# A change to a kernel

A Trainium2 kernel in raw Bass. Each change is traced through the code before it is run; then its result is given, and at the end why.

## The inputs

From the reference program:

~~~python
D_MODEL = 1024
BATCH = 1
SEQ = 1024
DEPTH = 2
N_MIXERS = 4
BLOCK = 128
CONV_K = 4
ROPE_THETA = 10000.0
EPS = 1e-6
LN_EPS = 1e-5
DEEPNORM_ALPHA = (2 * DEPTH) ** 0.25
DEEPNORM_BETA = (8 * DEPTH) ** -0.25
GDN_HEADS = 8
GDN_DK = 128
GDN_DV = 128
GDN_CHUNK = 64
GDN_QK = GDN_HEADS * GDN_DK
GDN_V = GDN_HEADS * GDN_DV
GDN_CONV = 2 * GDN_QK + GDN_V
GDN_IN = GDN_CONV + GDN_V + 2 * GDN_HEADS
SWA_HEADS = 16
SWA_KV_HEADS = 2
SWA_HD = 64
SWA_WINDOW = 128
SWA_Q = SWA_HEADS * SWA_HD
SWA_KV = SWA_KV_HEADS * SWA_HD
SWA_IN = SWA_Q + 2 * SWA_KV + SWA_Q
FOX_HEADS = 16
FOX_HD = 64
FOX_W = FOX_HEADS * FOX_HD
FOX_IN = 4 * FOX_W + FOX_HEADS
MLSTM_HEADS = 8
MLSTM_DQK = 64
MLSTM_DV = 128
MLSTM_CHUNK = 64
MLSTM_QKW = MLSTM_HEADS * MLSTM_DQK
MLSTM_V = MLSTM_HEADS * MLSTM_DV
MLSTM_IN = 2 * MLSTM_QKW + 3 * MLSTM_V + 2 * MLSTM_HEADS
kernel_name = "hybrid_interleaved_gdn_swa_fox_mlstm"
~~~

The reference program's inputs, by name, type and shape:

~~~text
x: float32 [1, 1024, 1024]
a_w_in: float32 [1, 1024, 4112]
a_conv: float32 [1, 4, 3072]
a_a_log: float32 [1, 8]
a_dt_bias: float32 [1, 8]
a_norm_g: float32 [1, 128]
a_w_out: float32 [1, 1024, 1024]
b_w_in: float32 [1, 1024, 2304]
b_sinks: float32 [1, 16]
b_w_out: float32 [1, 1024, 1024]
c_w_in: float32 [0, 1024, 4112]
c_f_bias: float32 [0, 16]
c_q_norm: float32 [0, 64]
c_k_norm: float32 [0, 64]
c_w_out: float32 [0, 1024, 1024]
d_w_in: float32 [0, 1024, 4112]
d_conv: float32 [0, 4, 1024]
d_gate_bias: float32 [0, 16]
d_norm_g: float32 [0, 128]
d_w_out: float32 [0, 1024, 1024]
ln_g: float32 [2, 1024]
ln_b: float32 [2, 1024]
~~~

## The kernel

This version passes the check below. Parts that the changes do not touch are left out, as marked.

~~~python
from contextlib import ExitStack
import numpy as np
import concourse.bass as bass
from concourse import mybir
F32 = mybir.dt.float32
F32R = mybir.dt.float32r
I32 = mybir.dt.int32
ALU = mybir.AluOpType
ACT = mybir.ActivationFunctionType
P = 128
SEQ = 1024
DM = 1024
NT = SEQ // P
NK = DM // P
HALF = 512
# ... lines 16 to 18 left out
NEG = -1e30
GH = 8
CONV_K = 4
QKV_TILES = 3 * GH
# ... lines 23 to 26 left out
SH = 16
HD = 64
KVH = 2
SWA_Z0 = 1280
SCALE = HD ** -0.5
UNITS = SH // 4 * NT
# ... lines 33 to 41 stand in the diff
STEP = 3
SCORE_BANKS = (5, 6, 7, 5)
SPAN = 6 * GROUP
# ... lines 45 to 81 left out
FIRST = 2 * GROUP + 7 * STEP
GATE_FROM = 18
GATE_SPLIT = 10
# ... lines 85 to 90 stand in the diff
    return i == 1 and t == NT - 1
def slices_before(n, refill):
    if n < 2:
# ... lines 94 to 97 left out
def plan(at, lag):
# ... lines 99 to 127 left out
class Link:
    def __init__(self, eng, sem):
        self.eng, self.sem, self.n = eng, sem, 0
    def next(self, ins):
        ins.then_inc(self.sem, 1)
        self.n += 1
    def wait(self):
        self.eng.wait_ge(self.sem, self.n)
def hybrid_trunk(nc, x, a_w_in, a_conv, a_a_log, a_dt_bias, a_norm_g, a_w_out, b_w_in, b_sinks, b_w_out,
                 ln_g, ln_b, rope_cos, rope_sin, out):
    wa = a_w_in[0]
    wb = b_w_in[0]
    w_out = [a_w_out[0], b_w_out[0]]
    blocks_in = nc.dram_tensor("blocks_in", [2, NT * 4, 32, 32], F32).ap()
# ... lines 142 to 147 stand in the diff
        def sem(name):
            return ctx.enter_context(nc.semaphore(name))
        taken = [0]
        def sbuf(stack, name, shape, dt=F32):
            taken[0] += -(-4 * int(np.prod(shape[1:])) // 32) * 32
            return stack.enter_context(nc.sbuf_tensor(name, shape, dt))
        ps = ctx.enter_context(nc.psum_tensor("ps", [P, 8, HALF], F32))
# ... lines 155 to 157 left out
        ident = sbuf(ctx, "ident", [P, P])
# ... lines 159 to 206 left out
        xr, uT = [[rows[i // 6].rearrange("p (c j) -> p c j", c=NT) for i in range(GH)] for rows in (low_rows, low_cols)]
        st.close()
        taken[0] = 0
        st = ExitStack()
# ... lines 211 to 226 stand in the diff
        sinr = sbuf(stp, "sinr", [P, NT, HD])
        rot = sbuf(stp, "rot", [P, 2, HALF])
        stp.close()
        taken[0] = after_projection
        stz = ExitStack()
        z_hi, z_lo = [None] * 2, [None] * 2
# ... lines 233 to 242 stand in the diff
        z_lo[0] = sbuf(stz, "z_lo0", [P, NK, P], F32R)
# ... lines 244 to 252 stand in the diff
        taken[0] = 0
        st = ExitStack()
        lng = sbuf(st, "lng", [P, DM])
        lnb = sbuf(st, "lnb", [P, DM])
        xres = sbuf(st, "xres", [P, 2, DM])
        yr = sbuf(st, "yr", [P, 2, DM])
        kv_hi = sbuf(st, "kv_hi", [P, NK, 2 * P], F32R)
        wo_hi, wo_lo = [None] * NK, [None] * NK
        for k in range(1, 5):
            wo_hi[k] = sbuf(st, f"wo_hi{k}", [P, DM], F32R)
        early = ExitStack()
        wo_early = sbuf(early, "wo_early", [P, DM])
        early.close()
        taken[0] -= 4 * DM
# ... lines 267 to 374 left out
        q_c = sem("q_const")
# ... lines 376 to 383 left out
        q_group = sem("q_group")
# ... lines 385 to 388 left out
        q_val = sem("q_val")
        z_rawd = sem("z_rawd")
        z_his = sem("z_his")
        z_los = sem("z_los")
        z_group = sem("z_group")
        z_th = sem("z_th")
        z_t = sem("z_t")
        s_s = sem("s_s")
        z_slice = sem("z_slice")
# ... lines 398 to 417 stand in the diff
        block = ctx.enter_context(nc.Block())
        def bank_free(eng, g):
            if g < QKV_GROUPS:
# ... lines 421 to 426 left out
        def _(sp):
# ... lines 428 to 470 left out
            def out_stage(i):
                s = L[i]
                for k in range(NK):
# ... lines 474 to 476 left out
                    if i == 1 and k == 0:
                        sp.wait_ge(z_los, NK)
                    if i == 1 and k == 1:
                        sp.wait_ge(z_group, 2 * (NK - 1))
# ... lines 481 to 489 left out
                for t in range(NT):
# ... lines 491 to 502 left out
                    else:
                        parts = 2 if last_tile(i, t) else 1
                        for n in range(parts):
                            cut = slice(DM // parts * n, DM // parts * (n + 1))
# ... lines 507 to 512 left out
            sp.dma_start(sinks[:, :], b_sinks[0].partition_broadcast(P)).then_inc(q_small, 16)
            sp.wait_ge(q_kvlo, 2)
            for n in range(SLICES):
                if n >= 2:
                    sp.wait_ge(q_lo, n - 1)
# ... lines 518 to 527 stand in the diff
                sp.wait_ge(L[1]["o"][j], 16 * (NT // 2 + j))
        @block.gpsimd
        def _(pool):
            steps = Link(pool, s_const)
            steps.next(pool.memset(ident[:, :], 0.0))
            steps.next(pool.memset(tri, 1.0))
            steps.next(pool.memset(w_raw[:, :, 16:P], 0.0))
            steps.next(pool.memset(xs[:, 0, 0:CONV_K - 1], 0.0))
            steps.wait()
            steps.next(pool.affine_select(out=ident[:, :], in_=ident[:, :], compare_op=ALU.not_equal, fill=1.0,
                                          base=0, pattern=[[-1, P]], channel_multiplier=1))
            steps.next(pool.affine_select(out=tri, in_=tri, compare_op=ALU.is_ge, fill=0.0,
                                          base=0, pattern=[[1, P]], channel_multiplier=-1))
# ... lines 541 to 543 left out
            def mask_decay(h):
                pool.wait_ge(s_gcb, 16 * (h + 1))
                pool.affine_select(out=decay[:, :, :], in_=decay[:, :, :], compare_op=ALU.is_ge, fill=NEG,
                                   base=0, pattern=[[0, NT], [1, P]], channel_multiplier=-1).then_inc(s_mask, 1)
# ... lines 548 to 560 left out
            for h in range(GH):
# ... lines 562 to 564 left out
                inner.wait()
                for g in range(4):
                    inner.next(pool.memset(flat[32 * g:32 * g + 32, g:256:36], 1.0))
                inner.wait()
                pool.wait_ge(s_pb, 64 * (h + 1))
                for m in range(31):
                    w, rows = 31 - m, m // 4 + 1
                    part = rank1[:, 0:rows * w].rearrange("p (a b) -> p a b", a=rows)
                    inner.next(pool.tensor_tensor(part, inverse[:, 0:rows, m:m + 1].broadcast_to([P, rows, w]),
                                                  blocks[:, m:m + 1, m + 1:32].broadcast_to([P, rows, w]), ALU.mult))
                    inner.wait()
                    last = pool.tensor_tensor(inverse[:, 0:rows, m + 1:32], inverse[:, 0:rows, m + 1:32], part, ALU.add)
                    if m < 30:
                        inner.next(last)
                        inner.wait()
# ... lines 580 to 585 left out
                    scale_output(h - 1)
            scale_output(GH - 1)
# ... lines 588 to 610 stand in the diff
            def project_input_gates(b, k0):
                for k in range(k0, k0 + NK // 2):
# ... lines 613 to 660 left out
            rows = CONV_K * QKV_TILES
            pe.transpose(ps[:, 2, 0:rows], conv_rows, ident[0:rows, 0:rows]).then_inc(s_ctr, 1)
# ... lines 663 to 706 left out
            def scores(h, pair):
# ... lines 708 to 717 left out
                for i in range(2):
                    cut = slice((2 * pair + i) * P, (2 * pair + i + 1) * P)
                    at = 2 * P * i
# ... lines 721 to 869 left out
            def project_tokens(n):
                for k in range(NK):
                    mm = project_step(n, k)
                mm.then_inc(q_group, 1)
# ... lines 874 to 906 left out
            def turn_tokens(n):
# ... lines 908 to 912 left out
                for c in range(2 if n < NT else 4):
                    mm = pe.transpose(ps[:, TURN_BANKS[n], c * P:(c + 1) * P], qr[:, n % 2, c * P:(c + 1) * P], ident[:, :])
                mm.then_inc(q_tr, 1)
            last = 2 * NT - 1
            for n in range(2, 3 * NT):
                if n == last - 1:
                    for k in range(NK):
                        for m in (n, last):
                            mm = project_step(m, k)
                            if k == NK - 1:
                                mm.then_inc(q_group, 1)
                        if k < NK - 1:
                            mm.then_inc(q_slice, 1)
# ... lines 926 to 942 stand in the diff
                if third == 0:
                    pe.wait_ge(z_los, j + 1)
                    if g:
                        pe.wait_ge(z_t, g)
                for i in range(8 * third, 8 * third + 8):
                    k, q = i // PASSES, i % PASSES
                    lhs = (z_hi, z_hi, z_lo)[q][j % 2]
                    rhs = (act_hi, act_lo, act_hi)[q]
                    mm = pe.matmul(ps[:, GATE_BANK, :], lhs[:, k, :], rhs[:, k, HALF * b:HALF * (b + 1)],
                                   start=(i == 0), stop=(i == GROUP - 1))
                    if i == GROUP - 1:
# ... lines 954 to 979 stand in the diff
            logits(1)
            turn_tokens(3 * NT - 2)
# ... lines 982 to 984 left out
            project_gate(0, 2)
            logits(2)
# ... lines 987 to 994 stand in the diff
                values(2 * k + 1)
# ... lines 996 to 1008 stand in the diff
            out_pair(1, 1)
            out_stage(1)
        @block.scalar
        def _(act):
# ... lines 1013 to 1021 left out
            def high(w):
# ... lines 1023 to 1025 left out
                act.activation(w_hi[w % 2][:, :, :], w_raw[:, :, :], ACT.Copy).then_inc(s_whi, 1)
# ... lines 1027 to 1029 left out
            for n in range(2 * NT):
                if n == 2:
                    act.wait_ge(s_wraw, 16)
                    act.activation(w_hi[1][:, :, 0:16], w_raw[:, :, 0:16], ACT.Copy).then_inc(s_whi, 1)
# ... lines 1034 to 1041 left out
                act.activation(act_hi[:, 4 * b:4 * b + 4, t * P:(t + 1) * P],
                               ps[:, 4 + n % 4, :].rearrange("p (k q) -> p k q", k=4), ACT.Copy).then_inc(s_xhi, 1)
# ... lines 1044 to 1047 left out
            def evacuate(g):
                b = g % 2
                act.wait_ge(s_group, g + 1)
                if g >= QKV_GROUPS:
# ... lines 1052 to 1055 left out
                    act.activation(th[:, :], ps[:, b, :], ACT.Tanh, scale=0.5).then_inc(s_zth, 1)
# ... lines 1057 to 1070 left out
                act.activation(xs[:, b, CONV_K - 1:], ps[:, b, :], ACT.Copy).then_inc(s_evac, 1)
# ... lines 1072 to 1082 left out
            act.activation(gt[:, 4], gt[:, 0], ACT.Exp).then_inc(s_ga, 1)
            act.wait_ge(s_gd, 2)
            own.next(act.activation(gt[:, 5], gt[:, 3], ACT.Exp))
            own.wait()
            act.activation(gt[:, 6], gt[:, 5], ACT.Ln, bias=1.0).then_inc(s_ga, 1)
            act.activation(bias2[:, 1, :], bias2[:, 1, :], ACT.Exp).then_inc(s_ga, 1)
# ... lines 1089 to 1092 left out
            act.activation(sc["exp"][:, :, :], sc["gc"][:, :, :], ACT.Exp).then_inc(s_ga, 1)
            act.activation(sc["kdec"][:, :, :], gt[:, 1], ACT.Exp).then_inc(s_ga, 1)
            act.activation(sc["elast"][:, :, :], gt[:, 0], ACT.Exp).then_inc(s_ga, 1)
            def sums(h, bank, out_sum, ready, done):
                for i in range(2):
                    act.wait_ge(ready, 2 * h + i + 1)
                    for c in range(4 * i, 4 * i + 4):
                        cut = ps[:, bank[i], (c - 4 * i) * P:(c - 4 * i + 1) * P]
                        act.activation(cut, cut, ACT.Square, accum_out=sc[out_sum][:, h, c:c + 1]).then_inc(done, 1)
# ... lines 1102 to 1107 left out
            def high_out(i, k):
# ... lines 1109 to 1114 left out
                else:
                    act.wait_ge(z_slice, min(k + 1, NK - 1))
                    if k == NK - 1:
                        act.wait_ge(z_group, 2 * NK)
                    act.wait_ge(s_bg, k + 1)
                act.activation(act_hi[:, k, :], (tok, bT)[i][:, k, :], ACT.Copy).then_inc(L[i]["ohi"], 1)
            def high_wo(i, k):
# ... lines 1122 to 1127 stand in the diff
            for kind, a, b in ACT_PLAN:
                h, r = a, a
                if kind == "WO":
# ... lines 1131 to 1164 left out
                elif kind == "L" and b == 0:
# ... lines 1166 to 1168 left out
                    act.activation(uT[r][96:128, :, 0:32], src[96:128], ACT.Copy).then_inc(s_ut, 1)
                elif kind == "L" and b == 2:
                    act.wait_ge(s_lv, 4 * r + 3)
                    act.activation(uT[r][64:128, :, :], ps[64:128, 5, :].rearrange("p (c j) -> p c j", c=NT),
                                   ACT.Copy).then_inc(s_ut, 1)
# ... lines 1174 to 1183 left out
            def out_stage(i):
# ... lines 1185 to 1197 left out
                for t in range(NT):
                    if i == 0 and t in (5, 7):
                        b = t // 2 - 2
                        act.wait_ge(q_kvraw, 16 * (b + 1))
                        act.activation(kv_hi[:, 4 * b:4 * b + 4, :], kv_raw[:, :, :], ACT.Copy).then_inc(q_kvhi, 1)
# ... lines 1203 to 1209 left out
            def high_gate(j):
                act.wait_ge(z_rawd, 16 * (j + 1))
                if j >= 2:
                    act.wait_ge(z_group, 2 * (j - 1))
                act.activation(z_hi[j % 2][:, :, :], z_raw[:, :, :], ACT.Copy).then_inc(z_his, 1)
            def high_slice(n):
# ... lines 1216 to 1218 left out
                act.activation(ws_hi[:, n % WR, :], ws_raw[:, n % 2, :], ACT.Copy).then_inc(q_hi, 1)
            for n in range(3 * NT):
                bl, t = n // NT, n % NT
                for m in slices_before(n, 12):
                    high_slice(m)
                if n == GATE_FROM:
# ... lines 1225 to 1231 stand in the diff
                                   ps[:, TURN_BANKS[n], 0:256].rearrange("p (a q) -> p a q", a=2), ACT.Copy)\
# ... lines 1233 to 1257 stand in the diff
                    act.wait_ge(z_t, g)
                act.activation(zt[:, :], ps[:, GATE_BANK, :], ACT.Tanh, scale=0.5).then_inc(z_th, 1)
            exponentials(0)
            exponentials(1)
# ... lines 1262 to 1269 stand in the diff
                    high_out(1, 0)
# ... lines 1271 to 1282 stand in the diff
        def _(dve):
            own = Link(dve, s_dve)
            def low(w):
                dve.wait_ge(s_whi, w + 2)
                dve.tensor_tensor(w_lo[w % 2][:, :, :], w_raw[:, :, :], w_hi[w % 2][:, :, :].bitcast(F32),
                                  ALU.subtract).then_inc(s_wlo, 1)
            for n in range(2 * NT):
                if n == 2:
                    dve.wait_ge(s_whi, 1)
                    dve.tensor_tensor(w_hi[1][:, :, 16:32], w_raw[:, :, 0:16], w_hi[1][:, :, 0:16].bitcast(F32),
                                      ALU.subtract).then_inc(s_wlo, 1)
# ... lines 1294 to 1298 left out
                dve.tensor_tensor(act_lo[cut], ps[:, 4 + n % 4, :].rearrange("p (k q) -> p k q", k=4),
                                  act_hi[cut].bitcast(F32), ALU.subtract).then_inc(s_xlo, 1)
            dve.wait_ge(s_ctr, 1)
            dve.tensor_scalar(convw[:, :, :], ps[:, 2, 0:CONV_K * QKV_TILES].rearrange("p (k w) -> p k w", k=CONV_K),
                              0.5, None, ALU.mult).then_inc(s_cw, 1)
            dve.wait_ge(s_crow, 64)
            own.next(dve.tensor_scalar(norm_g[:, :], norm_g[:, :], 0.5, None, ALU.mult))
            def piece(g, k):
                w, b = g // 2, g % 2
                if g >= QKV_GROUPS:
                    zacc = xs[:, b, CONV_K - 1:]
                    z = g - QKV_GROUPS
                    if k == 0:
# ... lines 1312 to 1315 left out
                        dve.scalar_tensor_tensor(zacc, th[:, :], 1.0, ps[:, b, :], ALU.add, ALU.mult).then_inc(s_zt, 1)
# ... lines 1317 to 1325 left out
                if k < CONV_K - 1:
# ... lines 1327 to 1330 left out
                    else:
                        own.wait()
                    ins = dve.scalar_tensor_tensor(conv[b], xs[:, b, k:k + HALF], convw[:, k, tile:tile + 1], conv[b],
                                                   ALU.mult, ALU.add)
                    if k == CONV_K - 2:
                        ins.then_inc(s_tap, 1)
# ... lines 1337 to 1430 left out
            for kind, a, b in DVE_PLAN:
# ... lines 1432 to 1464 left out
                elif kind == "R" and h >= 0:
                    dve.wait_ge(s_sso, NT * (h + 1))
                    own.wait()
                    dve.scalar_tensor_tensor(sc["sso"][:, h, :], sc["sso"][:, h, :], 1.0 / P,
                                             sc["aq"][:, h, :], ALU.mult, ALU.add).then_inc(s_of, 1)
                elif kind == "OS":
                    dve.wait_ge(s_fs, h + 1)
                    dve.reciprocal(sc["aq"][:, h, :], sc["sso"][:, h, :]).then_inc(s_orec, 1)
# ... lines 1473 to 1492 left out
                elif kind == "RE" and b >= 1:
# ... lines 1494 to 1496 left out
                    dve.scalar_tensor_tensor(resid[:, :].rearrange("p (a i) -> p a i", a=4),
                                             ps[:, 2, 0:P].rearrange("p (a i) -> p a i", a=4), sc["nexp"][:, r, b:b + 1],
                                             v_tok[r % 2][:, :, b, :], ALU.mult, ALU.add).then_inc(s_resid, 1)
                elif kind == "ST" and b < NT - 1:
# ... lines 1501 to 1503 left out
                    else:
                        dve.wait_ge(s_state, 7 * r + b)
                        dve.scalar_tensor_tensor(state[:, :], state[:, :], sc["elast"][:, r, b:b + 1],
                                                 ps[:, 4, 0:P], ALU.mult, ALU.add).then_inc(s_state, 1)
                elif kind == "OA":
# ... lines 1509 to 1511 left out
                            dve.wait_ge(s_ot, 2 * r)
                        dve.tensor_copy(o_tok[:, 0, :], ps[:, 3, P:2 * P]).then_inc(s_o, 1)
                    else:
# ... lines 1515 to 1528 stand in the diff
                s = L[i]
                own = Link(dve, s["dve"])
# ... lines 1531 to 1537 left out
                def low_x(t):
                    for b in range(2):
                        n = 2 * t + b
                        dve.wait_ge(s["xhi"], n + 1)
                        cut = (slice(None), slice(4 * b, 4 * b + 4), slice(t * P, (t + 1) * P))
                        dve.tensor_tensor(act_lo[cut], ps[:, 4 + (n + 2) % 4, :].rearrange("p (k q) -> p k q", k=4),
                                          act_hi[cut].bitcast(F32), ALU.subtract).then_inc(s["xlo"], 1)
                dve.wait_ge(s["params"], 32)
                for t in range(NT):
                    if i == 0 and t in (5, 7):
# ... lines 1548 to 1550 left out
                        dve.tensor_tensor(kv_lo[:, 4 * b:4 * b + 4, :], kv_raw[:, :, :],
                                          kv_hi[:, 4 * b:4 * b + 4, :].bitcast(F32), ALU.subtract).then_inc(q_kvlo, 1)
# ... lines 1553 to 1561 left out
                    for half in range(2):
# ... lines 1563 to 1565 left out
                        dve.scalar_tensor_tensor(yr[:, q, cut], x_old[:, cut], ALPHA, ps[:, OUT_BANKS[t] + half, :],
                                                 ALU.mult, ALU.add).then_inc(s["yev"], 1)
                        dve.wait_ge(s["yev"], 2 * t + half + 1)
                        own.next(dve.bn_stats(stats[:, q, half, :], yr[:, q, cut]))
                    own.wait()
                    own.next(dve.bn_aggr(mv[:, q, 0:2], stats[:, q, :, :].rearrange("p a b -> p (a b)")))
                    own.wait()
                    dve.tensor_scalar(mv[:, q, 2:3], mv[:, q, 1:2], LN_EPS, None, ALU.add).then_inc(s["st"], 1)
# ... lines 1574 to 1580 left out
                    own.wait()
                    for cut in cuts:
                        dve.scalar_tensor_tensor(dst[:, cut], yr[:, q, cut], mv[:, q, 3:4], lnb[:, cut],
                                                 ALU.mult, ALU.add).then_inc(s["ln"], 1)
# ... lines 1585 to 1590 left out
            def low_slice(n):
                dve.wait_ge(q_hi, n + 1)
                dve.tensor_tensor(ws_lo[:, n % WR, :], ws_raw[:, n % 2, :], ws_hi[:, n % WR, :].bitcast(F32),
                                  ALU.subtract).then_inc(q_lo, 1)
            dve.wait_ge(q_small, 48)
            for n in range(3 * NT):
# ... lines 1597 to 1599 left out
                dve.wait_ge(q_group, n + 1)
# ... lines 1601 to 1604 left out
                bank = TOKEN_BANKS[n % 4]
# ... lines 1606 to 1609 left out
                lo_sin = sinr[:, t:t + 1, 0:HD // 2].broadcast_to([P, heads, HD // 2])
                hi_sin = sinr[:, t:t + 1, HD // 2:HD].broadcast_to([P, heads, HD // 2])
                if n:
                    dve.wait_ge(q_rope, n)
                own.next(dve.tensor_tensor(a, src, cs, ALU.mult))
                own.next(dve.tensor_tensor(b[:, :, 0:HD // 2], src[:, :, HD // 2:HD], lo_sin, ALU.mult))
                own.next(dve.tensor_tensor(b[:, :, HD // 2:HD], src[:, :, 0:HD // 2], hi_sin, ALU.mult))
                own.wait()
                if bl == 0:
                    dst = qr[:, n % 2, 0:2 * w].rearrange("p (h e d) -> p h e d", h=KVH, e=2)
                    twice = [P, KVH, 2, HD]
                    dve.tensor_tensor(dst, a.unsqueeze(2).broadcast_to(twice), b.unsqueeze(2).broadcast_to(twice),
                                      ALU.add).then_inc(q_rope, 1)
# ... lines 1623 to 1663 stand in the diff
                if j >= 3:
# ... lines 1665 to 1694 stand in the diff
            low_out(1, 2)
            out_stage(1)
# ... lines 1697 to 1719 left out
~~~

## The check

Each version is built for the chip and then run in the instruction-level simulator with its race detector on. The run must end, and the outputs must be finite and agree with the reference within bounds. A version can fail by a data race, a semaphore race, a deadlock, NaN or inf, wrong values, a read of memory that it has not written, or a refusal by the build. The simulator fills memory that was never written with NaN and refuses most reads of bytes that still belong to an earlier tile.

## Change 1, to the kernel above

~~~diff
--- before.py
+++ after.py
@@ -33,9 +33,10 @@
 WR = 9
 SLICES = 2 * NK
 TOKEN_BANKS = (0, 1, 6, 7)
-LOGIT_BANKS = (1, 3)
-GATE_BANK, VALUE_BANK, PROB_BANK = 0, 5, 6
-TURN_BANKS = [2 + n % 2 for n in range(3 * NT - 3)] + [VALUE_BANK, VALUE_BANK, PROB_BANK]
+BAND = 5
+WIDE = 32 * BAND
+GATE_BANK, VALUE_BANK = 0, 5
+TURN_BANKS = [2 + n % 2 for n in range(3 * NT - 3)] + [5, 5, 6]
 PAIRS = UNITS // 2
 PASSES = 3
 GROUP = NK * PASSES
@@ -85,6 +86,14 @@
 OUT_BANKS = (0, 2, 4, 0, 2, 0, 2, 0)
 EARLY, EARLY_OUT = (3, 2), (3, 3)
 OUT_SLOT = ((0, 1, 2, 0, 1, 0, 1, 3), (0, 1, 2, 0, 1, 2, 0, 1))
+def unit(v):
+    k = v // 2
+    x = (k + v) % 2
+    return k, x, k // 4, 2 * (k % 4) + x
+def place(k, x):
+    return 2 * k + (k + x) % 2
+def last_rows_bank(k):
+    return 4 if k == PAIRS - 1 else 1 + 2 * ((k + 1) % 2)
 def last_use(i, k):
     return max(m for m in range(k) if OUT_SLOT[i][m] == OUT_SLOT[i][k])
 def last_tile(i, t):
@@ -142,6 +151,7 @@
     gc_rows = nc.dram_tensor("gc_rows", [16, HALF], F32).ap()
     gc_heads = gc_rows.rearrange("(h a) (c j) -> h (a c) j", a=2, c=4)
     blocks_out = nc.dram_tensor("blocks_out", [2, NT * 4, 32, 32], F32).ap()
+    v_rows_out = nc.dram_tensor("v_rows_out", [NT, P, P], F32).ap()
     v_turn = nc.dram_tensor("v_turn", [2, P, SEQ], F32).ap()
     ctx = ExitStack()
     with ctx:
@@ -211,16 +221,17 @@
         bT = sbuf(st, "bT", [P, NK, SEQ])
         st1 = ExitStack()
         kd = sbuf(st1, "kd", [P, 2, P + SEQ])
-        vv = sbuf(st1, "vv", [P, 1 + NT, P])
-        window = sbuf(st1, "window", [P, P])
+        edges = sbuf(st1, "edges", [P, 2, 32])
+        first_band = sbuf(st1, "first_band", [P, WIDE])
         sinks = sbuf(st1, "sinks", [P, SH])
-        neg_sinks = sbuf(st1, "neg_sinks", [P, SH])
         after_projection = taken[0]
         raw_at = 4 * (NK + 2 * (NK - 1)) * DM + 512
         stp = ExitStack()
         ws_hi = sbuf(stp, "ws_hi", [P, WR, HALF], F32R)
         ws_lo = sbuf(stp, "ws_lo", [P, WR, HALF], F32R)
         qr = sbuf(stp, "qr", [P, 2, HALF])
+        vv = sbuf(stp, "vv", [P, NT, P])
+        corner = sbuf(stp, "corner", [P, 2, P])
         room = sbuf(stp, "room", [P, (spare_at - taken[0]) // 4])
         kv_lo = sbuf(stp, "kv_lo", [P, NK, 2 * P], F32R)
         cosr = sbuf(stp, "cosr", [P, NT, HD])
@@ -233,10 +244,12 @@
         z_hi[1] = sbuf(stz, "z_hi1", [P, NK, P], F32R)
         z_lo[1] = sbuf(stz, "z_lo1", [P, NK, P], F32R)
         zt = sbuf(stz, "zt", [P, HALF])
-        logit_near = sbuf(stz, "logit_near", [P, 2, 4, P])
-        both_T = sbuf(stz, "both_T", [P, 2, 4, P])
-        prob = sbuf(stz, "prob", [P, 2, 2, 4, P])
-        sm = {n: sbuf(stz, "sm_" + n, [P, 2, 4]) for n in ("max", "neg", "sum", "off", "sink", "den", "rden")}
+        room0 = sbuf(stz, "room0", [P, 16])
+        v_rows = sbuf(stz, "v_rows", [P, 4 * NT, P])
+        prob = sbuf(stz, "prob", [P, 2, BAND, 4, 32])
+        logit = [[None, None], [None, None]]
+        logit[1][0] = sbuf(stz, "logit10", [P, 4, WIDE + 1])
+        sm = {n: sbuf(stz, "sm_" + n, [P, 2, 2, 4]) for n in ("neg", "sum", "rden")}
         room1 = sbuf(stz, "room1", [P, (raw_at - 512 - 12 * DM - taken[0]) // 4])
         zg = sbuf(stz, "zg", [P, 3, SEQ])
         room3 = sbuf(stz, "room3", [P, P])
@@ -244,9 +257,9 @@
         room2 = sbuf(stz, "room2", [P, (spare_at - taken[0]) // 4])
         z_raw = sbuf(stz, "z_raw", [P, NK, P])
         z_hi[0] = sbuf(stz, "z_hi0", [P, NK, P], F32R)
-        room4 = sbuf(stz, "room4", [P, DM])
-        logit_far = sbuf(stz, "logit_far", [P, 2, 4, P])
-        logit = [(logit_far, logit_near)[u // 2][:, u % 2] for u in range(4)]
+        for side in range(2):
+            logit[0][side] = sbuf(stz, f"logit0{side}", [P, 4, WIDE + 1])
+        logit[1][1] = sbuf(stz, "logit11", [P, 4, WIDE + 1])
         stz.close()
         st1.close()
         st.close()
@@ -398,20 +411,16 @@
         s_neg = sem("s_neg")
         s_e = sem("s_e")
         s_norm = sem("s_norm")
+        s_rden = sem("s_rden")
         s_pt = sem("s_pt")
-        s_both = sem("s_both")
-        s_pe0 = sem("s_pe0")
-        s_pe1 = sem("s_pe1")
+        s_vd = sem("s_vd")
+        s_vr = sem("s_vr")
+        s_ob3 = sem("s_ob3")
         s_pv = sem("s_pv")
         s_ob = sem("s_ob")
         s_bg = sem("s_bg")
-        def unit_logits(u):
-            at = LOGIT_BANKS[u % 2]
-            return ps[:, at:at + 2, :].rearrange("p a (b j) -> p (a b) j", b=2)
-        def previous_keys(u):
-            return unit_logits(u)[:, :, 0:P]
-        def own_keys(u):
-            return unit_logits(u)[:, :, P:2 * P]
+        def unit_logits(x):
+            return ps[:, 1 + 2 * x:3 + 2 * x, :].rearrange("p a (b j) -> p (a b) j", b=2)
         wa_tiles = wa.rearrange("(k p) n -> p k n", p=P)
         wb_tiles = wb.rearrange("(k p) n -> p k n", p=P)
         kv_raw = ws_raw[:, :, :].rearrange("p a (b n) -> p (a b) n", b=2)
@@ -518,10 +527,17 @@
                 bl, k = n // NK, n % NK
                 sp.dma_start(ws_raw[:, n % 2, :], wb[k * P:(k + 1) * P, HALF * bl:HALF * (bl + 1)])\
                   .then_inc(q_raw[n % 2], 16)
-            sp.wait_ge(q_group, NT)
+            sp.wait_ge(q_val, NT)
+            sp.dma_start(v_rows_out.rearrange("t p d -> p t d"), vv[:, :, :]).then_inc(s_vd, 16)
             for j in range(NK):
                 if j:
                     sp.wait_ge(z_los, j)
+                if j == 2:
+                    sp.wait_ge(s_vd, 16)
+                    sp.wait_ge(q_group, 3 * NT)
+                    for a in range(4):
+                        sp.dma_start(v_rows[32 * a:32 * a + 32, :, :],
+                                     v_rows_out.rearrange("t (b i) d -> i (t b) d", b=4)).then_inc(s_vr, 16)
                 sp.dma_start(z_raw[:, :, :], wb_tiles[:, :, SWA_Z0 + P * j:SWA_Z0 + P * (j + 1)]).then_inc(z_rawd, 16)
             out_stage(1)
             for j in range(2):
@@ -588,23 +604,40 @@
             pool.wait_ge(L[0]["xlo"], 2 * NT)
             steps = Link(pool, q_c)
             steps.next(pool.memset(kd[:, :, 0:P], 0.0))
-            steps.next(pool.memset(vv[:, 0, :], 0.0))
-            steps.next(pool.memset(window[:, :], 0.0))
+            steps.next(pool.memset(corner[:, :, :], 0.0))
             steps.wait()
-            steps.next(pool.affine_select(out=window[:, :], in_=window[:, :], compare_op=ALU.is_ge, fill=NEG,
+            steps.next(pool.affine_select(out=corner[:, 0, :], in_=corner[:, 0, :], compare_op=ALU.is_gt, fill=NEG,
+                                          base=0, pattern=[[1, P]], channel_multiplier=-1))
+            steps.next(pool.affine_select(out=corner[:, 1, :], in_=corner[:, 1, :], compare_op=ALU.is_ge, fill=NEG,
                                           base=0, pattern=[[-1, P]], channel_multiplier=1))
+            steps.next(pool.memset(first_band[:, :], 0.0))
+            steps.wait()
+            for a in range(4):
+                rows = slice(32 * a, 32 * a + 32)
+                steps.next(pool.tensor_copy(edges[rows, :, :], corner[rows, :, rows]))
+                steps.wait()
+                steps.next(pool.tensor_copy(first_band[rows, WIDE - 32:WIDE], corner[rows, 1, rows]))
+                steps.wait()
+                steps.next(pool.memset(first_band[rows, 0:P - 32 * a], NEG))
+                steps.wait()
             pool.wait_ge(z_his, 1)
             pool.wait_ge(q_lo, SLICES)
             pool.tensor_tensor(z_lo[0][:, :, :], z_raw[:, :, :], z_hi[0][:, :, :].bitcast(F32), ALU.subtract)\
                 .then_inc(z_los, 1)
-            for u in range(UNITS):
-                pool.wait_ge(s_both, u + 1)
-                if u >= 2:
-                    pool.wait_ge(s_pv, u - 1)
-                pool.affine_select(out=prob[:, u % 2, 0], in_=both_T[:, u % 2], compare_op=ALU.is_gt, fill=0.0,
-                                   base=0, pattern=[[0, 4], [-1, P]], channel_multiplier=1).then_inc(s_pe0, 1)
-                pool.affine_select(out=prob[:, u % 2, 1], in_=both_T[:, u % 2], compare_op=ALU.is_ge, fill=0.0,
-                                   base=0, pattern=[[0, 4], [1, P]], channel_multiplier=-1).then_inc(s_pe1, 1)
+            def low_gate(j):
+                pool.wait_ge(z_his, j + 1)
+                if j >= 2:
+                    pool.wait_ge(z_group, 2 * (j - 1))
+                pool.tensor_tensor(z_lo[j % 2][:, :, :], z_raw[:, :, :], z_hi[j % 2][:, :, :].bitcast(F32),
+                                   ALU.subtract).then_inc(z_los, 1)
+            for v in range(UNITS):
+                k, x, jj, n = unit(v)
+                probs = logit[k % 2][x][:, :, 0:WIDE]
+                pool.wait_ge(s_rden, v + 1)
+                pool.tensor_tensor(probs, probs, sm["rden"][:, k % 2, x, :].unsqueeze(2).broadcast_to([P, 4, WIDE]),
+                                   ALU.mult).then_inc(s_norm, 1)
+                if v % 4 == 0 and v // 4 + 1 < NK:
+                    low_gate(v // 4 + 1)
         @block.tensor
         def _(pe):
             pe.wait_ge(s_const, 6)
@@ -926,17 +959,21 @@
                 elif n != last:
                     project_tokens(n)
                 turn_tokens(n - 2)
-            pe.wait_ge(q_c, 4)
-            pe.wait_ge(q_val, NT)
-            def logits(u):
-                jj, n = u // NT, u % NT
-                if u >= 2:
-                    pe.wait_ge(s_e, u - 1)
-                for i in range(4):
-                    r = 64 * (i % 2)
-                    mm = pe.matmul(ps[:, LOGIT_BANKS[u % 2] + i % 2, 256 * (i // 2):256 * (i // 2 + 1)],
-                                   bT[r:r + 64, 2 * jj + i // 2, n * P:(n + 1) * P],
-                                   kd[r:r + 64, jj // 2, n * P:(n + 2) * P], start=True, stop=True)
+            pe.wait_ge(q_c, 17)
+            def logits(v):
+                k, x, jj, n = unit(v)
+                if k:
+                    pe.wait_ge(s_e, place(k - 1, x) + 1)
+                if k >= 2 and v % 2:
+                    pe.wait_ge(s_ob3, k - 1)
+                for b in range(2):
+                    for a in range(4):
+                        at = n * P + 32 * a
+                        for e in range(2):
+                            r = 64 * e
+                            mm = pe.matmul(ps[32 * a:32 * a + 32, 1 + 2 * x + e, 256 * b:256 * b + WIDE],
+                                           bT[r:r + 64, 2 * jj + b, at:at + 32], kd[r:r + 64, jj // 2, at:at + WIDE],
+                                           start=True, stop=True)
                 mm.then_inc(s_s, 1)
             def project_gate(g, third):
                 j, b = g // 2, g % 2
@@ -954,26 +991,27 @@
                         mm.then_inc(z_group, 1)
                     elif g == PAIRS - 1 and q == PASSES - 1:
                         mm.then_inc(z_slice, 1)
-            def turn_probs(u):
-                pe.wait_ge(s_norm, u + 1)
-                if u >= 2:
-                    pe.wait_ge(s_both, u - 1)
-                for i in range(4):
-                    mm = pe.transpose(ps[:, PROB_BANK + u % 2, i * P:(i + 1) * P], logit[u % 4][:, i, :], ident[:, :])
-                mm.then_inc(s_pt, 1)
-            def values(u):
-                jj, n = u // NT, u % NT
+            def values(v):
+                k, x, jj, n = unit(v)
                 kv = jj // 2
-                pe.wait_ge(s_pe0, u + 1)
-                pe.wait_ge(s_pe1, u + 1)
-                if u >= 2 and u % 2 == 0:
-                    pe.wait_ge(s_ob, u // 2)
-                at = 256 * (u % 2)
-                for e in range(2):
-                    for w in range(2):
-                        mm = pe.matmul(ps[64 * e:64 * e + 64, VALUE_BANK, at:at + 256].rearrange("p (a q) -> p a q", a=2),
-                                       vv[:, n + w, 64 * kv:64 * kv + 64],
-                                       prob[:, u % 2, w, 2 * e:2 * e + 2, :], start=(w == 0), stop=(w == 1))
+                pe.wait_ge(s_pt, v + 1)
+                if v == 0:
+                    pe.wait_ge(s_vr, 64)
+                if v % 2 == 0:
+                    pe.wait_ge(s_e, min(v + 3, UNITS))
+                    if k:
+                        pe.wait_ge(s_ob, 2 * k)
+                for i in range(BAND):
+                    for a in range(4):
+                        row = 4 * (n - 1) + a + i
+                        if row < 0:
+                            continue
+                        bank = last_rows_bank(k) if a == 3 else VALUE_BANK + a
+                        for e in range(2):
+                            mm = pe.matmul(ps[64 * e:64 * e + 64, bank, 64 * x:64 * x + 64],
+                                           v_rows[32 * a:32 * a + 32, row, 64 * kv:64 * kv + 64],
+                                           prob[32 * a:32 * a + 32, x, i, 2 * e:2 * e + 2, :].rearrange("p h q -> p (h q)"),
+                                           start=(i == 0 or row == 0), stop=(i == BAND - 1))
                 mm.then_inc(s_pv, 1)
             pe.wait_ge(q_tev, 3 * NT - 3)
             logits(0)
@@ -987,8 +1025,6 @@
             logits(3)
             pe.wait_ge(q_tev, 3 * NT)
             for k in range(PAIRS - 1):
-                turn_probs(2 * k)
-                turn_probs(2 * k + 1)
                 for third in range(3):
                     project_gate(k + 1, third)
                 values(2 * k)
@@ -996,13 +1032,12 @@
                 if k + 2 < PAIRS:
                     logits(2 * k + 4)
                     logits(2 * k + 5)
-            turn_probs(UNITS - 2)
-            turn_probs(UNITS - 1)
             pe.wait_ge(L[1]["olo"], 1)
             pe.wait_ge(L[1]["wolo"], 1)
             pe.wait_ge(z_t, PAIRS)
+            pe.wait_ge(s_e, UNITS)
+            pe.wait_ge(s_ob3, PAIRS - 1)
             out_step(1, 0, 0)
-            pe.wait_ge(s_e, UNITS)
             out_step(1, 1, 0)
             values(UNITS - 2)
             values(UNITS - 1)
@@ -1122,6 +1157,8 @@
                 act.wait_ge(L[i]["wr"][OUT_SLOT[i][k]], 16 * OUT_SLOT[i][:k + 1].count(OUT_SLOT[i][k]))
                 if k == 6 and i == 0:
                     act.wait_ge(s_group, 2 * TILES)
+                elif k == 1 and i == 1:
+                    act.wait_ge(z_t, PAIRS)
                 elif k == 2 and i == 1:
                     act.wait_ge(s_pv, UNITS)
                 act.activation(wo[i][0][k][:, :], out_raw[i][OUT_SLOT[i][k]], ACT.Copy).then_inc(L[i]["wohi"], 1)
@@ -1225,7 +1262,7 @@
                     high_gate(0)
                 if bl == 0:
                     act.wait_ge(q_rope, n + 1)
-                    act.activation(vv[:, t + 1, :], ps[:, TOKEN_BANKS[n % 4], P:2 * P], ACT.Copy).then_inc(q_val, 1)
+                    act.activation(vv[:, t, :], ps[:, TOKEN_BANKS[n % 4], P:2 * P], ACT.Copy).then_inc(q_val, 1)
                 act.wait_ge(q_tr, n + 1)
                 if bl == 0:
                     act.activation(kd[:, :, (t + 1) * P:(t + 2) * P],
@@ -1233,25 +1270,25 @@
                        .then_inc(q_tev, 1)
                 else:
                     act.activation(bT[:, 4 * (bl - 1):4 * bl, t * P:(t + 1) * P],
-                                   ps[:, TURN_BANKS[n], :].rearrange("p (a q) -> p a q", a=4), ACT.Copy)\
+                                   ps[:, TURN_BANKS[n], :].rearrange("p (a q) -> p a q", a=4), ACT.Copy, scale=SCALE)\
                        .then_inc(q_tev, 1)
-            def exponentials(u):
-                act.wait_ge(s_neg, u + 1)
-                if u >= 2:
-                    act.wait_ge(s_norm, u - 1)
-                if u >= 4:
-                    act.wait_ge(s_pt, u - 3)
+            def exponentials(v):
+                k, x, jj, n = unit(v)
+                act.wait_ge(s_neg, v + 1)
+                if v >= 4:
+                    act.wait_ge(s_pt, v - 3)
                 for i in range(4):
-                    act.activation(logit[u % 4][:, i, :], own_keys(u)[:, i, :], ACT.Exp, scale=SCALE,
-                                   bias=sm["neg"][:, u % 2, i:i + 1], accum_out=sm["sum"][:, u % 2, i:i + 1])
-                act.activation(sm["sink"][:, u % 2, :], sm["off"][:, u % 2, :], ACT.Exp).then_inc(s_e, 1)
-            def probs(u):
-                act.wait_ge(s_pt, u + 1)
-                if u >= 2:
-                    act.wait_ge(s_pe0, u - 1)
-                    act.wait_ge(s_pe1, u - 1)
-                act.activation(both_T[:, u % 2], ps[:, PROB_BANK + u % 2, :].rearrange("p (i q) -> p i q", i=4), ACT.Copy)\
-                   .then_inc(s_both, 1)
+                    ins = act.activation(logit[k % 2][x][:, i, :], unit_logits(x)[:, i, 0:WIDE + 1], ACT.Exp,
+                                         bias=sm["neg"][:, k % 2, x, i:i + 1],
+                                         accum_out=sm["sum"][:, k % 2, x, i:i + 1])
+                ins.then_inc(s_e, 1)
+            def last_rows(k):
+                jj, n = k // 4, 2 * (k % 4)
+                act.wait_ge(s_pv, 2 * k + 2)
+                act.activation(bT[:, 2 * jj:2 * jj + 2, n * P:(n + 2) * P]
+                               .rearrange("p b (x a q) -> p b x a q", x=2, a=4)[:, :, :, 3, :],
+                               ps[:, last_rows_bank(k), 0:P].rearrange("p (x b q) -> p b x q", x=2, b=2),
+                               ACT.Copy, scale=0.5).then_inc(s_ob3, 1)
             def tanh_gate(g):
                 act.wait_ge(z_group, g + 1)
                 if g:
@@ -1262,8 +1299,6 @@
             tanh_gate(0)
             high_gate(1)
             for k in range(PAIRS - 1):
-                probs(2 * k)
-                probs(2 * k + 1)
                 exponentials(2 * k + 2)
                 exponentials(2 * k + 3)
                 if k == PAIRS - 2:
@@ -1271,12 +1306,12 @@
                     act.wait_ge(s_bg, 6)
                     high_wo(1, 0)
                 tanh_gate(k + 1)
+                last_rows(k)
                 if k % 2 and (k + 3) // 2 < NK:
                     high_gate((k + 3) // 2)
             high_wo(1, 1)
-            probs(UNITS - 2)
             high_out(1, 1)
-            probs(UNITS - 1)
+            last_rows(PAIRS - 1)
             high_out(1, 2)
             out_stage(1)
         @block.vector
@@ -1515,14 +1550,9 @@
                         dve.wait_ge(s_oq, 7 * r + b)
                         dve.tensor_tensor(o_tok[:, b, :], ps[:, 3, P:2 * P], q_state[:, :], ALU.add)\
                            .then_inc(s_o, 1)
-            def low_gate(j):
-                dve.wait_ge(z_his, j + 1)
-                if j >= 2:
-                    dve.wait_ge(z_group, 2 * (j - 1))
-                dve.tensor_tensor(z_lo[j % 2][:, :, :], z_raw[:, :, :], z_hi[j % 2][:, :, :].bitcast(F32),
-                                  ALU.subtract).then_inc(z_los, 1)
             def apply_gate(j):
-                dve.wait_ge(s_ob, NT // 2 * (j // 2 + 1))
+                dve.wait_ge(s_ob, NT * (j // 2 + 1))
+                dve.wait_ge(s_ob3, NT // 2 * (j // 2 + 1))
                 dve.wait_ge(z_t, 2 * (j + 1))
                 dve.tensor_tensor(bT[:, j, :], zg[:, (j + 1) % 3, :], bT[:, j, :], ALU.mult).then_inc(s_bg, 1)
             def out_stage(i):
@@ -1623,41 +1653,44 @@
                 else:
                     dve.tensor_tensor(qr[:, n % 2, :].rearrange("p (h d) -> p h d", h=heads), a, b, ALU.add)\
                        .then_inc(q_rope, 1)
-            dve.wait_ge(q_c, 4)
-            def biased(u):
-                jj, n, q = u // NT, u % NT, u % 2
-                dve.wait_ge(s_s, u + 1)
-                keys = own_keys(u)
+            dve.wait_ge(q_c, 17)
+            def biased(v):
+                k, x, jj, n = unit(v)
+                dve.wait_ge(s_s, v + 1)
+                keys = unit_logits(x)
+                if k % 4 == 0:
+                    own.next(dve.tensor_copy(keys[:, :, WIDE].rearrange("p (a b) -> p a b", a=2),
+                                             sinks[:, 4 * jj:4 * jj + 4].rearrange("p (b a) -> p a b", a=2)))
                 if n:
-                    own.next(dve.copy_predicated(keys, window[:, :].bitcast(I32).unsqueeze(1).broadcast_to([P, 4, P]),
-                                                 previous_keys(u)))
+                    ends = keys[:, :, 0:WIDE].rearrange("p h (c i) -> p h c i", i=32)[:, :, 0:BAND:BAND - 1, :]
+                    own.next(dve.tensor_tensor(ends, ends, edges[:, :, :].unsqueeze(1).broadcast_to([P, 4, 2, 32]),
+                                               ALU.add))
                 else:
-                    own.next(dve.tensor_tensor(keys, keys, window[:, :].unsqueeze(1).broadcast_to([P, 4, P]), ALU.add))
+                    own.next(dve.tensor_tensor(keys[:, :, 0:WIDE], keys[:, :, 0:WIDE],
+                                               first_band[:, :].unsqueeze(1).broadcast_to([P, 4, WIDE]), ALU.add))
                 own.wait()
-                own.next(dve.tensor_reduce(sm["max"][:, q, :], keys, mybir.AxisListType.X, ALU.max))
-                own.wait()
-                if u >= 2:
-                    dve.wait_ge(s_e, u - 1)
-                own.next(dve.scalar_tensor_tensor(sm["neg"][:, q, :], sm["max"][:, q, :], -SCALE,
-                                                  neg_sinks[:, 4 * jj:4 * jj + 4], ALU.mult, ALU.min))
-                own.wait()
-                dve.tensor_tensor(sm["off"][:, q, :], sm["neg"][:, q, :], neg_sinks[:, 4 * jj:4 * jj + 4],
-                                  ALU.subtract).then_inc(s_neg, 1)
-            def normalized(u):
-                q = u % 2
-                dve.wait_ge(s_e, u + 1)
-                own.next(dve.tensor_tensor(sm["den"][:, q, :], sm["sum"][:, q, :], sm["sink"][:, q, :], ALU.add))
-                own.wait()
-                own.next(dve.reciprocal(sm["rden"][:, q, :], sm["den"][:, q, :]))
-                own.wait()
-                dve.tensor_tensor(logit[u % 4], logit[u % 4],
-                                  sm["rden"][:, q, :].unsqueeze(2).broadcast_to([P, 4, P]), ALU.mult).then_inc(s_norm, 1)
+                dve.tensor_reduce(sm["neg"][:, k % 2, x, :], keys[:, :, 0:WIDE + 1], mybir.AxisListType.X, ALU.max,
+                                  negate=True).then_inc(s_neg, 1)
+            def inverted(v):
+                k, x, jj, n = unit(v)
+                dve.wait_ge(s_e, v + 1)
+                dve.reciprocal(sm["rden"][:, k % 2, x, :], sm["sum"][:, k % 2, x, :]).then_inc(s_rden, 1)
+            def turned(v):
+                k, x, jj, n = unit(v)
+                dve.wait_ge(s_norm, v + 1)
+                if k:
+                    dve.wait_ge(s_pv, 2 * k)
+                dve.transpose(prob[:, x].rearrange("p c h q -> p h c q"),
+                              logit[k % 2][x][:, :, 0:WIDE].rearrange("p h (c i) -> p h c i", i=32)).then_inc(s_pt, 1)
             def branch(k):
-                jj, n = 2 * k // NT, 2 * k % NT
+                jj, n = k // 4, 2 * (k % 4)
                 dve.wait_ge(s_pv, 2 * k + 2)
-                dve.tensor_scalar(bT[:, 2 * jj:2 * jj + 2, n * P:(n + 2) * P].rearrange("p a (u q) -> p a u q", u=2),
-                                  ps[:, VALUE_BANK, :].rearrange("p (u a q) -> p a u q", u=2, a=2), 0.5, None,
-                                  ALU.mult).then_inc(s_ob, 1)
+                for b in range(2):
+                    dve.tensor_scalar(bT[:, 2 * jj + b, n * P:(n + 2) * P]
+                                      .rearrange("p (x a q) -> p a x q", x=2, a=4)[:, 0:3],
+                                      ps[:, VALUE_BANK:VALUE_BANK + 3, 0:P]
+                                      .rearrange("p a (x b q) -> p a x b q", x=2, b=2)[:, :, :, b, :], 0.5, None,
+                                      ALU.mult).then_inc(s_ob, 1)
             def gate(g):
                 j, b = g // 2, g % 2
                 dve.wait_ge(z_th, g + 1)
@@ -1665,30 +1698,32 @@
                     dve.wait_ge(s_bg, j - 2)
                 dve.scalar_tensor_tensor(zg[:, (j + 1) % 3, HALF * b:HALF * (b + 1)], zt[:, :], 1.0, ps[:, GATE_BANK, :],
                                          ALU.add, ALU.mult).then_inc(z_t, 1)
-            own.next(dve.tensor_scalar(neg_sinks[:, :].rearrange("p (j a b) -> p j a b", a=2, b=2),
-                                       sinks[:, :].rearrange("p (j b a) -> p j a b", a=2, b=2), -1.0, None, ALU.mult))
             dve.wait_ge(q_rope, 3 * NT)
-            own.wait()
             biased(0)
             biased(1)
-            normalized(0)
-            normalized(1)
+            inverted(0)
+            inverted(1)
             gate(0)
             for k in range(PAIRS - 1):
                 biased(2 * k + 2)
                 biased(2 * k + 3)
-                normalized(2 * k + 2)
-                if k % 2 == 0 and k // 2 + 1 < NK:
-                    low_gate(k // 2 + 1)
-                normalized(2 * k + 3)
+                if k:
+                    branch(k - 1)
+                turned(2 * k)
+                turned(2 * k + 1)
+                inverted(2 * k + 2)
                 if k >= 4 and k % 4 < 2:
                     apply_gate(k // 4 * 2 - 2 + k % 4)
+                inverted(2 * k + 3)
                 if k == PAIRS - 2:
                     low_out(1, 0)
+                    dve.wait_ge(s_pt, UNITS - 2)
                     low_wo(1, 0)
                 gate(k + 1)
-                branch(k)
-            dve.wait_ge(s_pt, UNITS - 2)
+            turned(UNITS - 2)
+            turned(UNITS - 1)
+            branch(PAIRS - 2)
+            dve.wait_ge(s_pt, UNITS)
             low_wo(1, 1)
             low_out(1, 1)
             branch(PAIRS - 1)
~~~

### Trace

1. Hunks in order.
 - Constants: `BAND = 5`, `WIDE = 160`, value banks start at 5. New helpers `unit`, `place`, `last_rows_bank`.
 - DRAM scratch `v_rows_out`.
 - SBUF: `vv` moves from `st1` into `stp` after `qr`; `corner`, `edges` and `first_band` replace `window`; `stz` gains `v_rows`, a new `prob` and 161-wide `logit`.
 - Semaphores: `s_rden`, `s_vd`, `s_vr`, `s_ob3` added; `s_both`, `s_pe0`, `s_pe1` gone.
 - SP: stores `vv`, reloads it four times into `v_rows`.
 - Pool: masks, normalisation, `low_gate`.
 - PE: banded logits in 32-row strips; values in four row tiles.
 - ACT: scale moved to `bT`, sink column in the exponential, `last_rows`, extra `high_wo` wait.
 - DVE: edge masks, negated max, 32x32 transposes, `branch` one trip later.

2. Index helpers. v=0: k=0, x=0. v=1: x=1. v=2: k=1, x=1. v=3: x=0. `place(1,1)` = 2+0 = 2 and `place(1,0)` = 3. They invert `unit`.

3. Logit banks. Unit x writes banks 1+2x+e. The two row tiles (e=0 on partitions 0-63, e=1 on 64-127) go to different banks, as the Trainium skill's PSUM page demands of row tiles. Each matmul is a closed group, so a `start` clearing the bank's bits harms nothing. Column 160 holds the sink, rewritten for both x at k = 0, 4, 8, 12. `last_rows` uses columns 0:128 and leaves it alone. Head order: index 2e+b against `(b a)` of sinks, head 2b+e. It agrees.

4. Can values overwrite live logits? Values of pair k, strip a=3, go to bank 1+2((k+1)%2), which holds unit 2k+2. `pe.wait_ge(s_e, min(v + 3, UNITS))` at v=2k demands that unit's exponential. k=0: bank 3, s_e>=3, unit 2 has x=1. Then logits(2k+5) reuses that bank, waiting `s_ob3 >= k+1`. logits(2k+4) uses the other side and waits s_e>=2k+4. At k=15 bank 4 is taken with s_e>=32. Guarded.

5. Value arithmetic. `prob[32a+i, x, c, h, q]` is the probability of query 32a+q at key 32c+i. Key block is 4(n-1)+a+c, and `v_rows` is indexed `(t b)`, the same number. For n=0, a=0 only i=4 runs, with row=0 and `start`; for a=3 the first is i=1. Four row tiles use four distinct banks. Correct.

6. Masks. For c=0, `is_gt` keeps key offset > query offset; for c=4, `is_ge` keeps key <= query. `first_band` blanks columns 0:128-32a. Pool increments: 2 + 2 + 1 + 12 = 17, matching `q_c, 17`. The repeated max with `negate=True` includes the sink column, and the accumulated sum includes it too.

7. Deadlock. PE trip k: `project_gate(k+1)` needs z_t>=k+1, from the previous DVE trip. `values(2k)` needs s_pt, which needs s_norm from Pool, and s_ob>=2k from branches 0..k-1; DVE runs `branch(k - 1)` before `turned(2k)`. Pool's `low_gate(2)` follows v=4 and waits z_his>=3; ACT's `high_gate(2)` follows `last_rows(1)`, which needs values(3), whose normalisation Pool has already issued. At k=4 `apply_gate(0)` needs s_ob>=8 (branches 0-3, two each) and s_ob3>=4. No cycle is seen.

8. Reuse of `logit`: exponentials(4) wait s_pt>=1, unit 0, same side x=0; exponentials(5) wait s_pt>=2, unit 1. `prob[:, x]` waits s_pv>=2k. Both are closed.

9. Where does `vv` now lie, and who reuses it? Addresses in `taken` bytes, starting at 0 with `bT`:
 - bT 32768; kd 2·1152·4 = 9216, to 41984; edges 256, to 42240; first_band 640, to 42880; sinks 64, so `after_projection` = 42944.
 - ws_hi 18432, to 61376; ws_lo, to 79808; qr 4096, to 83904; vv 4096: **83904-88000**; corner to 89024.

10. The overlaying `stz`: z_hi1, z_lo1 and zt reach 53184; room0 53248; v_rows 69632; prob 74752; logit10 2576, padded to 2592, 77344; three sm of 64 give 77536. `room1` pads to raw_at - 512 - 12288. raw_at = 4·22·1024+512 = 90624, so `zg` is 77824-90112, each slot 4096. Slot 1 is 81920-86016. Its first half ends at 83968, 64 bytes past the start of vv; its second half is 83968-86016, wholly inside vv.

11. Who writes slot 1? `gate(g)` writes `zg[:, (j + 1) % 3, ...]`: g=0 and g=1 both have j=0, so slot 1. Gate(0) touches vv's first 64 bytes per partition, gate(1) the next 2048.

12. Who still reads vv? `sp.dma_start(v_rows_out..., vv[:, :, :]).then_inc(s_vd, 16)`. The only wait on `s_vd` is SP's, at j == 2. Is gate(0) behind it by some path? Gate(0) waits z_th>=1, from ACT's tanh, from PE's z_group 1, from z_los>=1, from Pool on z_his 1, from ACT on z_rawd 16. The j=0 load is issued right after the store with no wait on s_vd. The Trainium skill's DMA page says completion is not FIFO per issuing engine, so z_rawd says nothing of the store having finished.

13. Other paths for gate(1): in DVE trip 0 it follows turned(0), turned(1) and the inversions, which go through Pool and ACT exponentials, and z_th>=2 from `project_gate(1)`, issued before `values(0)`. `s_vr`, which follows s_vd, is first waited on in `values(0)`. `branch(0)` comes in trip 1, so only gate(2) onward is ordered. `if j >= 3` waits on s_bg do not apply. Neither gate(0) nor gate(1) is ordered after the store's read.

14. The neighbours of that overlay do close: `corner` is read only by Pool before `q_c, 17`; v_rows over ws_hi and ws_lo is loaded after `q_group, 3 * NT`; `qr` slot 1 is read by the last turn, whose PE line is left out.

15. Weighing. In time the store is probably long finished, so values would be right and no hang or NaN is expected. But the race detector sees a DMA read of vv and a VectorE write of zg on the same bytes with nothing between them. What could save the version is a detector that takes one queue's DMAs as ordered, which the skill's DMA page denies. Forecast: a data race at gate(0), with gate(1) behind it.

Verdict before the run: it fails with a data race (chance of passing: 27 in 100).

### Result

The version passed the check. It also gave the right result on a Trainium2 chip.

## Why change 1 passed

A near version failed with a data race:

~~~text
RaceCondition: Single-core race (core 0)
WRITE(wo_hi5) without proper synchronization with prior op READ(zt) which is DVE instruction #1120, but this WRITE is only synchronized with DVE instructions through #1115.
Prior Instruction I-13527 : DVE TensorScalarPtr wait:S[s_bg]>=5 out=[dt.float32@zg_set+2560:[[3072, 128], [1, 512]]] in=[dt.float32@zt_set:[[512, 128], [1, 512]], 1, dt.float32@ps_set:[[4096, 128], [1, 512]]] op0=AluOpType.add reverse0=False op1=AluOpType.mult reverse1=False apply_transpose=False is_tensor_scalar_addr=False is_scalar_tensor_tensor=True is_tensor_tensor_scan=False negate_second_output=False  update:S[z_t]++1
[cut]
~~~

From that version to this one:

~~~diff
--- before.py
+++ after.py
@@ -1158,4 +1158,6 @@
                 if k == 6 and i == 0:
                     act.wait_ge(s_group, 2 * TILES)
+                elif k == 1 and i == 1:
+                    act.wait_ge(z_t, PAIRS)
                 elif k == 2 and i == 1:
                     act.wait_ge(s_pv, UNITS)
~~~

The near version's message names a write of `wo_hi5` against `gate(15)` reading `zt`: slot 2, second half, `zg_set+2560`. `after_projection` falls from 47232 to 42944 bytes, so `zt` moves from 55424-57472 to 51136-53184. If `wo_hi5` follows `wo_hi4`, which ends at 49152, it covers 49152-53248 (its allocation is left out, so likely). `high_wo(1, 1)` follows `tanh_gate(15)` on ACT, and nothing else printed made it wait for DVE's read. The added `act.wait_ge(z_t, PAIRS)` does: `gate(15)` raises `z_t` to 16. The earlier layout kept `zt` beyond 53248.

The other risk, the `vv` store against `gate(0)` and `gate(1)`, also closes. The store and the j=0 `z_raw` load both leave from SP, and both have a slowest dimension of 128 on each side, so k = 16. The Trainium skill's DMA page states that within one queue of one engine a later descriptor's completion guarantees that an earlier one has finished reading, though not writing. `act.wait_ge(z_rawd, 16 * (j + 1))` covers all 16 engines, and the chain `z_his`, `z_los`, `z_group`, `z_th` carries it to the gates. They only overwrite bytes the store reads, so finished reading suffices.

The trace in hindsight. Step 12 went wrong: "so z_rawd says nothing of the store having finished." It used the completion rule, which warns of a k = 1 DMA passing a k = 16 one, where the hazard was an overwrite of bytes being read. The same DMA page gives the read guarantee, and the printed shapes give k = 16 for both transfers. Steps 13 and 15 repeat the error; the addresses in steps 9 to 11 recount correctly, and the overlap is real.

No step tested the added `elif k == 1 and i == 1:`; step 1 merely listed it. Step 10 placed `zt` up to 53184 yet never asked which later weight tile lands there. The printed `lng` to `wo_hi4` allocations sum to 49152, which points at the next tile. The deadlock, mask and bank steps stand on the printed lines.

To carry over. When a layout change lets a compute write reuse a DMA's source, check whether a later DMA on the same queue, spread over the same engines, has completed: that bounds the earlier reads. When tiles shift in an overlay, recheck each later tile that now covers them.
